# A change to a kernel

A Trainium2 kernel in raw Bass. Each change is traced through the code before it is run; then its result is given, and at the end why.

## The inputs

From the reference program:

~~~python
D_MODEL = 1024
BATCH = 1
SEQ = 1024
DEPTH = 2
GRID_W = 64
CTX_LEN = 256
CONV_WIDTH = 3
D_CONV = 512
N_DIFF_HEADS = 4
DIFF_QK_DIM = 64
DIFF_V_DIM = 128
D_ATTN = N_DIFF_HEADS * DIFF_V_DIM
N_FOURIER_GROUPS = 8
FOURIER_GROUP = D_MODEL // N_FOURIER_GROUPS
D_FF = 4 * D_MODEL
Q_BLOCK = 128
ROPE_BASE = 10000.0
LN_EPS = 1e-6
SUBLN_EPS = 1e-5
DEEPNORM_ALPHA = (2.0 * DEPTH) ** 0.25
DEEPNORM_BETA = (8.0 * DEPTH) ** -0.25
N_EVEN = (DEPTH + 1) // 2
N_ODD = DEPTH // 2
COL_CONV = 3 * D_CONV
COL_Q = N_DIFF_HEADS * 2 * DIFF_QK_DIM
COL_K = N_DIFF_HEADS * 2 * DIFF_QK_DIM
COL_V = D_ATTN
Q0 = COL_CONV
K0 = Q0 + COL_Q
V0 = K0 + COL_K
D_IN = V0 + COL_V
DEPTH_2 = 1
N_META = 16
D_MIX = D_MODEL
D_POOL = D_MIX // 4
POOL_WINDOWS = (2, 4, 8, 16)
POOL_GROUPS = len(POOL_WINDOWS)
POOL_GW = D_POOL // POOL_GROUPS
D_CONV_2 = D_MIX // 4
CONV_K = 31
D_RNN = D_MIX - D_POOL - D_CONV_2
RG_HEADS = 8
RG_HD = D_RNN // RG_HEADS
RG_CONV_K = 4
RG_C = 8.0
D_FF_2 = 4 * D_MODEL
def setup_inputs(seed=0):
    out = dict(first_inputs(seed))
    for name, value in second_inputs(seed + 1).items():
        if name != "x":
            out[name + "_2"] = value
    return out
def setup_inputs(seed=0):
    import zlib
    import numpy as np
    out = dict(_drawn_inputs(seed))
    spreads = {}
    factors = {'ctx': 4.651,
     'ada_b': 4.2,
     'lambda_qk': 8.0,
     'subln_g': 8.0,
     'convb_dw_b_2': 6.079,
     'convb_ln_g_2': 3.813,
     'convb_ln_b_2': 8.0,
     'rg_b_a_2': 31.682,
     'rg_b_x_2': 8.0,
     'pool_scale_2': 3.05}
    for name, (base, spread) in spreads.items():
        noise = np.random.default_rng([zlib.crc32(name.encode()), seed]).standard_normal(out[name].shape)
        drawn = base * np.exp(spread * noise) if base else spread * noise
        out[name] = __import__('jax').numpy.asarray(drawn.astype(out[name].dtype))
    for name, factor in factors.items():
        out[name] = (out[name] * factor).astype(out[name].dtype)
    return out
~~~

## The kernel

This version passes the check below. Parts that the changes do not touch are left out, as marked.

~~~python
import math
from contextlib import ExitStack
import numpy as np
import concourse.bass as bass
from concourse import mybir
P = 128
F32 = mybir.dt.float32
F32R = mybir.dt.float32r
ALU = mybir.AluOpType
ACT = mybir.ActivationFunctionType
AX_X = mybir.AxisListType.X
T = 1024
D = 1024
TT = T // P
KT = D // P
CH = 512
NCH = T // CH
TPC = CH // P
CTX = 256
CTT = CTX // P
D_FF = 4096
# ... lines 22 to 31 left out
META = 16
# ... lines 33 to 38 left out
N_PAGE = 13
# ... lines 40 to 43 left out
PAIRS = D_FF // (2 * P)
# ... lines 45 to 47 left out
STEPS_OF = 4
# ... lines 49 to 54 left out
    start, at, groups = {}, 0, []
# ... lines 56 to 67 left out
        self.sem, self.step, self.of = sem, step, of
        self.count, self.value = 0, {}
    def inc(self, *key):
        self.count += self.step
        if key and key in self.value and self.value[key] != self.count:
            raise ValueError(f"{self.sem} {key} is signalled twice or in another order")
        self.value[key] = self.count
        return self.sem, self.step
    def also(self, *key):
        self.value[key] = self.count
    def at(self, *key):
        if key not in self.value and not self.of.counting:
            raise KeyError(f"{self.sem} {key}")
        return self.sem, self.value.get(key, 0)
    def now(self):
        return self.sem, self.count
# ... lines 84 to 86 left out
    def wait_ge(self, sem, value):
        if value > self.seen.get(id(sem), 0):
            self.seen[id(sem)] = value
            self.engine.wait_ge(sem, value)
# ... lines 91 to 96 left out
    def take(self, on, key, *free, slot=None):
        if slot is None:
            slot = self.n % self.size
            self.n = slot + 1
        for signal, of in self.free[slot]:
            on.wait_ge(*signal.at(*of))
        self.free[slot] = free
        self.where[key] = slot
        return slot
    def of(self, *key):
        return self.where.get(key, 0)
# ... lines 108 to 113 left out
    def __init__(self, pieces, after=None, gate=None, zero=False, size=UNIT, ada=None, att=None,
                 two_phase=None):
        self.pieces, self.after, self.gate, self.zero = pieces, after, gate, zero
        self.size, self.ada, self.att, self.two_phase = size, ada, att, two_phase
        self.spot, self.before, self.left_by = None, [], ()
class Kernel:
# ... lines 120 to 131 left out
    def flag(self, name, step=1):
# ... lines 133 to 137 left out
    def place(self, name, at, shape, dtype=F32):
        return self.nc.alloc_sbuf_tensor_at(name, shape, dtype, offset=self.base + at)
    def allocate(self):
        self.base = (self.nc.sbuf_base + 31) // 32 * 32
        self.col_at, self.col_groups, n_cols = vector_columns()
        at = 0
# ... lines 144 to 155 left out
        self.eps = sb("eps", [P, 3])
        self.small = sb("small", [P, N_SMALL, 16])
# ... lines 158 to 167 left out
        raw_at = at
# ... lines 169 to 172 left out
        u_at = at
# ... lines 174 to 176 left out
        self.H = sb("H", [P, TT, D])
# ... lines 178 to 184 left out
        KB = 1024
        place = self.place
        self.page = place("page", raw_at, [P, N_PAGE, 2, CH])
        self.page_r = place("page_r", raw_at, [P, N_PAGE, 2, CH], F32R)
        self.act_page = place("act_page", r_at, [P, 2 * FB, 2, CH])
# ... lines 190 to 192 left out
        self.ada_land = place("ada_land", self.temp_at + 6 * KB, [P, UNIT])
# ... lines 194 to 238 left out
        assert xc_at + 24 * TM + 32 <= r_at + 44 * KB and self.base + at <= self.nc.sbuf_usable_end, (at, xc_at - r_at)
        half = [P, HALF_K, CH]
        self.pair_raw = [place(f"pair_raw{i}", r_at + (16 + 8 * i) * KB, [P, KT, 2, P]) for i in range(2)]
        self.stash = {(0, 0): place("stash00", r_at + 16 * KB, half), (0, 1): place("stash01", r_at + 24 * KB, half),
                      (1, 0): place("stash10", raw_at + 12 * KB, half), (1, 1): place("stash11", m_at, half)}
        self.row_sum = {"5": place("row_sum5", h_at, [P, 2, HALF_K, CH], F32R),
                        "6": place("row_sum6", h_at + 16 * KB, [P, 2, HALF_K, CH], F32R),
# ... lines 246 to 251 stand in the diff
        self.d_q = dram("d_q", (HEADS, P, T))
        self.d_k = dram("d_k", (HEADS, P, T))
# ... lines 254 to 257 left out
        self.d_h = {name: dram(f"d_h_{name}", (TT, P, D)) for name in TWO_PHASE}
        self.d_act = {name: dram(f"d_act_{name}", (len(PRODUCTS), PAIRS, P, CH)) for name in TWO_PHASE}
        self.banks, self.act_temp, self.stages, self.smalls = Ring(8), Ring(3), Ring(4), Ring(N_SMALL)
# ... lines 261 to 263 left out
        self.up_done, self.down_done = s("up_done"), s("down_done")
        self.gate_turned, self.pe_done, self.ada_taken = s("gate_turned"), s("pe_done"), s("ada_taken")
        self.cc_ok, self.rooted, self.hat_ok = s("cc_ok"), s("rooted"), s("hat_ok")
# ... lines 267 to 269 left out
        self.act_done, self.normed = s("act_done"), s("normed")
        self.ada_row_ok = s("ada_row_ok")
        self.consts_ok, self.cols_ok, self.lam_ok = s("consts_ok"), s("cols_ok"), s("lam_ok")
        self.step, self.measured, self.scaled = s("dve_step"), s("measured"), s("scaled")
        self.ada_x_ok, self.mod_ok, self.lo, self.gated_ok = s("ada_x_ok"), s("mod_ok"), s("lo"), s("gated_ok")
        self.h_added, self.gate_spread = s("h_added"), s("gate_spread")
# ... lines 276 to 289 left out
        self.lambda_in, self.cos_in, self.sin_in, self.conv_read = d("lambda_in"), d("cos_in"), d("sin_in"), d("conv_read")
        self.out_store = [d(f"out_store{i}") for i in range(9)]
        self.h_back = [d(f"h_back{i}") for i in range(TT)]
        self.pair_in = [d(f"pair_in{i}") for i in range(2)]
        self.act_in = [d(f"act_in{i}") for i in range(4)]
        self.even_in = [d(f"even_in{i}") for i in range(STEPS_OF)]
        self.odd_in = [d(f"odd_in{i}") for i in range(STEPS_OF)]
        self.row_g_in, self.row_b_in, self.meta_in = d("row_g_in"), d("row_b_in"), d("meta_in")
        self.gelu_out, self.gelu_back = [d(f"gelu_out{i}") for i in range(3)], [d(f"gelu_back{i}") for i in range(4)]
    def columns(self, name, i=0, n=1):
        at = self.col_at[name] + i
# ... lines 301 to 305 left out
    def plan_units(self):
        a = self.a
        units = []
        def up(w, col):
            v = w[:, col:col + P].rearrange("(k p) m -> p k m", p=P)
            units.append(Unit([(lambda r: r[:].rearrange("p (k m) -> p k m", k=KT), v)]))
        def down(w, row, gate=None):
# ... lines 313 to 353 left out
        def queries(h):
            for half in range(2):
                units.append(Unit(twice(self.d_q, h, 0, half * CH, CH, 0) + twice(self.d_q, h, 1, half * CH, CH, CH),
                                  after=both("q", h), att=("q", h, half)))
        for h in range(HEADS):
# ... lines 359 to 363 left out
            units.append(Unit(twice(self.d_kc, h, 0, 0, CTX, 0) + twice(self.d_kc, h, 1, 0, CTX, CTX) +
                              [(lambda r, h=h: self.V[h % 2][:, T:KEYS].rearrange("p (k n) -> p k n", k=CTT),
                                v[:, TT:TT + CTT, :])],
                              after=[("kc", h), ("v", TT), ("v", TT + 1)], att=("x", h, 0)))
            units.append(Unit([(lambda r: r[:, 0:T].rearrange("p (k n) -> p k n", k=TT), v[:, 0:TT, :])],
                              after=[("v", t) for t in range(TT)], att=("v", h, 0)))
# ... lines 370 to 406 left out
        order, blk_first = {}, {}
# ... lines 408 to 423 left out
        self.first, at = {}, 0
# ... lines 425 to 433 left out
    def place_units(self):
        conv, mix, fout, in2 = (self.first[name] for name in ("conv", "mix", "fout", "in2"))
        slots = dict(zip(range(mix, mix + 8), (0, 1, 2, 3, 4, 0, 1, 2)))
# ... lines 437 to 439 left out
        left = [[] for _ in range(N_PAGE)]
        ring = 0
        for u in self.units:
            if u.two_phase:
                name = u.two_phase[0]
                for page, step in zip((9, 10, 11, 12, 0, 1, 2, 3), (3, 3, 2, 2, 1, 1, 0, 0)):
# ... lines 446 to 452 stand in the diff
                self.place_mlp_unit(u, left)
# ... lines 454 to 518 left out
        u.before = [("product", (name, blk - 1), "6")] if blk and (what, j) == ("u", 1) else left[hi] + (left[lo] if early else [])
        left[hi] = left[lo] = [("done", u.s)]
# ... lines 521 to 523 left out
        u.hi, u.lo = (self.page_r[:, page].rearrange("p a n -> p (a n)") for page in (hi, lo))
# ... lines 525 to 538 left out
    def wait_left(self, on, ends):
        for kind, *of in ends:
            if kind == "done":
                on.wait_ge(*self.free_slot(*of))
            elif kind == "weight":
# ... lines 544 to 551 stand in the diff
                on.wait_ge(*(self.ada_taken if of[0].ada[:2] in ((0, 1), (0, 0)) else self.ada_x_ok).at(*of[0].ada))
            else:
                on.wait_ge(*(self.att_lo.at("w", of[0].s) if of[0].att else self.low_done(of[0].s)))
    def product_done(self, stage, p):
        return self.down_done.at(stage, p, TPC - 1)
def sync_program(k, sp):
    on = Waits(sp)
    a, at = k.a, 0
    for g, used in enumerate(k.col_groups):
        sp.dma_start(k.temp[g][0:used, 0:P], a["vectors"][at:at + used, :]).then_inc(*k.vec_in[g].inc())
        at += used
    for u in k.units:
# ... lines 564 to 571 left out
        for dst, src in u.pieces:
            sp.dma_start(dst(u.raw), src).then_inc(*k.landing(u).inc())
# ... lines 574 to 580 left out
def act_hi(k, act, on, hi, src, *key):
    return act.copy(hi, src).then_inc(*k.hi.inc(*key))
def dve_lo(k, dve, on, lo, src, hi, *key):
    on.wait_ge(*k.hi.at(*key))
    return dve.tensor_tensor(lo, src, hi.bitcast(F32), ALU.subtract).then_inc(*k.lo.inc(*key))
# ... lines 586 to 607 left out
    before = {4: 0, 5: 1, 6: 4, 7: 6}
# ... lines 609 to 640 left out
def dve_mod(k, dve, on, layer, part, conds=1):
# ... lines 642 to 644 left out
    bias = k.columns("ada_b", 48 * layer + KT * part, KT)
# ... lines 646 to 651 left out
    banks = [k.banks.take(on, ("gate", layer, which, i), (k.gate_ok, (layer, which))) for i in range(2)]
# ... lines 653 to 703 left out
def act_root(k, act, on, rows, *key):
    s = k.small[0:rows, k.smalls.of(*key), :]
    on.wait_ge(*k.measured.at(*key))
    act.activation(s[:, 14:15], s[:, 13:14], ACT.Sqrt, bias=k.eps[0:rows, 0:1]).then_inc(*k.rooted.inc(*key))
# ... lines 708 to 727 left out
        banks = [k.banks.take(on, ("ada row", part, half), (k.ada_row_ok, (part, half))) for half in range(2)]
# ... lines 729 to 761 left out
def act_start(k, act, on):
# ... lines 763 to 768 left out
    def hat(t):
        src, dst, _ = token_tile(k, t)
        act_root(k, act, on, P, "x", t)
        scale, bias = scale_bias(k, P, False, "x", t)
        on.wait_ge(*k.scaled.at("x", t))
        act.activation(dst, src, ACT.Identity, bias=bias, scale=scale).then_inc(*k.hat_ok.inc("x", t))
        load(t + 3)
# ... lines 776 to 787 left out
def dve_start(k, dve, on):
# ... lines 789 to 792 left out
    at = 0
# ... lines 794 to 808 left out
    def hat(t):
        src, _, landed = token_tile(k, t)
        on.wait_ge(*landed.at("in"))
        dve_measure(k, dve, on, src, P, D, False, "x", t)
        dve_scale(k, dve, on, P, False, "x", t)
# ... lines 814 to 827 left out
def pe_turn_chunk(k, pe, on, stage, c, src, ready, groups=range(KT), slots=(None,)):
# ... lines 829 to 848 left out
def dve_turn_chunk(k, dve, on, stage, c, between=None):
# ... lines 850 to 955 left out
def act_project(k, act, on):
    on.wait_ge(*k.mod_ok.at(0, 0))
    scale, shift = (lambda i: k.mod[:, 0, 8 + i:9 + i]), (lambda i: k.mod[:, 0, i:i + 1])
    nothing = lambda: None
    def context():
        on.wait_ge(*k.turned.at("ctx", KT // 2 - 1))
        for j in range(KT):
            t = k.act_temp.take(on, ("ctx", j), (k.lo, ("uc", j)))
            v = k.temp[t]
            act.activation(v[:, 0:CTX], k.bank("ctx", j // 2)[:, (j % 2) * CTX:(j % 2 + 1) * CTX], ACT.Identity,
                           bias=k.mod_ctx[:, j:j + 1], scale=k.mod_ctx[:, 8 + j:9 + j]).then_inc(*k.taken.inc("ctx", j))
# ... lines 967 to 1162 left out
    for part, (first, n) in enumerate(SCORE_PARTS):
# ... lines 1164 to 1169 left out
    (first, n), b = T_PARTS[part], T_BANKS[part]
# ... lines 1171 to 1220 left out
    k.banks.n = 6
# ... lines 1222 to 1257 left out
def act_attention(k, act, on):
# ... lines 1259 to 1265 left out
        first, n = T_PARTS[part]
        act_hi(k, act, on, k.PT[i % 2][:, first:first + n, :].rearrange("p k n -> p (k n)"),
               k.psum[:, T_BANKS[part], 0:n * P], "PT", i, part)
    def exponential(i, c):
# ... lines 1270 to 1279 left out
        act.activation(dst[:], score_columns(k, c), ACT.Exp, bias=sm[:, c:c + 1],
                       accum_out=sm[:, 2 + c:3 + c]).then_inc(*k.exp_done.inc(c, i))
    for i in range(len(STEPS) + 4):
# ... lines 1283 to 1302 left out
        if i >= 4:
# ... lines 1304 to 1306 left out
            act.activation(k.temp[3][:, 0:P], k.O[qt // TPC][:, qt % TPC, h * P:(h + 1) * P], ACT.Square,
                           accum_out=k.sumsq[:, qt, h:h + 1]).then_inc(*k.act_done.inc("sumsq", i - 4))
# ... lines 1309 to 1312 left out
    dve.tensor_tensor(k.stage[n][:], k.bank("up", "project", ("conv", CONV_LAST), c), k.cv[1][:, c * CH:(c + 1) * CH],
                      ALU.mult).then_inc(*k.dve_done.inc("conv", CONV_LAST, c))
# ... lines 1315 to 1388 left out
def pe_down_tile(k, pe, on, stage, tt, units, operands, ready, slots=(None, None)):
    banks = [k.banks.take(on, ("down", stage, tt, half), (k.h_added, (stage, tt, half)), slot=slots[half]) for half in range(2)]
# ... lines 1391 to 1403 left out
    for tt in range(2):
# ... lines 1405 to 1408 left out
        for tt in range(2):
# ... lines 1410 to 1429 left out
def pe_conv_tile(k, pe, on, tt, slots=(None, None)):
# ... lines 1431 to 1441 left out
    for tt in range(TT):
        if tt in HEADS_AT:
# ... lines 1444 to 1451 left out
    for tt in range(TT):
# ... lines 1453 to 1458 left out
    act.activation(ss, ss, ACT.Sqrt, bias=k.eps[:, 1:2], scale=1.0 / P).then_inc(*k.rooted.inc("sumsq"))
# ... lines 1460 to 1471 left out
    for tt in range(TT):
        act_boundary(k, act, on, BOUNDARY[0], tt)
def dve_mix_out(k, dve, on):
# ... lines 1475 to 1485 left out
    for tt in range(TT):
# ... lines 1487 to 1499 left out
    ready = lambda tt: on.wait_ge(*k.h_added.at("mix0", tt, 1))
    for tt in range(TT):
# ... lines 1502 to 1506 left out
class Boundary:
    def __init__(self, name, down, rows, rms, scale, shift, from_u, fourier=False):
        self.name, self.down, self.rows, self.rms = name, down, rows, rms
        self.scale, self.shift, self.from_u, self.fourier = scale, shift, from_u, fourier
        self.order = FOLD_ORDER if fourier else tuple(range(TT))
        self.on_pool = TT - 2 if from_u else TT - 1
    @property
# ... lines 1514 to 1520 stand in the diff
    def place(self, k, tt):
        if self.fourier:
            return k.XF[:, tt, :]
        if self.from_u and tt < TPC:
            return k.XHall[:, tt, :]
        return k.XH[tt // TPC][:, tt % TPC, :]
# ... lines 1527 to 1529 left out
        return self.from_u and not self.rows and tt in (5, 7)
    def hat(self, k, tt):
        return (k.dve_hat if self.on_vector(tt) else k.hat_ok).at(self.name, tt)
    def gained(self, k, tt):
        if not self.rows:
            return k.h_added.at(self.down, tt, 1)
        return (k.pool_gained if self.by_pool(tt) else k.dve_gained).at(self.name, tt)
    def place_free(self, k, on, tt):
        if self.held_back(tt):
            on.wait_ge(*k.down_done.at(self.down, TT - 1, 1))
# ... lines 1540 to 1546 stand in the diff
            on.wait_ge(*k.up_done.at(self.down, FB - 1, 0 if self.fourier and tt < TPC else NCH - 1))
        elif self.name == "post0":
# ... lines 1549 to 1553 left out
    def u_free(self, k, on, c):
        if self.from_u:
            on.wait_ge(*k.down_done.at(self.down, TPC - 1 if c == 0 else TT - 1, 1))
        elif self.behind and c == 0:
            on.wait_ge(*k.lo.at("weight", self.behind, STEPS_OF * FIRST_DONE - 1))
            on.wait_ge(*k.folded.at(self.behind, "down", 1, "6", STEPS_OF - 1))
        elif self.behind:
            on.wait_ge(*k.up_done.at(self.behind, "4", PAIRS - 1))
        else:
            on.wait_ge(*k.up_done.at(self.down, FB - 1, c))
# ... lines 1564 to 1584 left out
        pe_turn_chunk(k, pe, on, b.name, 0, [b.place(k, t) for t in range(TPC)], lambda t: on.wait_ge(*b.hat(k, t)),
                      groups)
# ... lines 1587 to 1593 left out
    pe_turn_chunk(k, pe, on, b.name, 1, [b.place(k, t) for t in range(TPC, TT)], lambda t: on.wait_ge(*b.hat(k, t)))
def act_hat(k, act, on, b, t):
    if not b.on_vector(t):
        b.place_free(k, on, t)
        scale, bias = scale_bias(k, P, b.rms, b.name, "pre", t)
# ... lines 1599 to 1601 left out
def act_normed(k, act, on, b, t):
    h = k.H[:, t, :]
    scale, bias = scale_bias(k, P, False, b.name, "post", t)
    on.wait_ge(*k.scaled.at(b.name, "post", t))
    act.activation(h, h, ACT.Identity, bias=bias, scale=scale).then_inc(*k.normed.inc(b.name, t))
def act_last_tile(k, act, on, b, n):
    def roots(which, *tiles):
        for t in tiles:
            act_root(k, act, on, P, b.name, which, t)
    def hats(*tiles):
        for t in tiles:
            act_hat(k, act, on, b, t)
    def units(n):
        for s in b.late_units(k, n):
            act_weights(k, act, on, s)
    if n < TPC:
        roots("post", n)
        if n >= 2:
            roots("pre", n - 2)
        act_normed(k, act, on, b, n)
        return
    if n == TPC:
        hats(0, 1, 2, 3)
    if n == TT - 3:
        act_turn_chunk(k, act, on, b.name, 0, lambda i: b.scale(k, i), lambda i: b.shift(k, i),
                       lambda: b.u_free(k, on, 0))
    roots("post", n)
    if b.by_pool(n):
        act_normed(k, act, on, b, n)
    if n == TT - 2:
        roots("pre", 4)
        hats(4)
        units(1)
    if n == TT - 1:
        roots("pre", 5)
        hats(5)
        roots("pre", 6)
        hats(6)
        roots("pre", 7)
        hats(7)
def act_first_half_rest(k, act, on, b, t):
    act_root(k, act, on, P, b.name, "pre", t)
def act_fold_tile(k, act, on, b, n):
    root = lambda which, at: act_root(k, act, on, P, b.name, which, b.order[at])
    hat = lambda at: act_hat(k, act, on, b, b.order[at])
# ... lines 1647 to 1666 left out
def act_boundary(k, act, on, b, tt):
    def hat(t):
        act_hat(k, act, on, b, t)
# ... lines 1670 to 1711 left out
def dve_gain(k, dve, on, b, t):
    h = k.H[:, t, :]
    mean, scale = k.small[:, k.smalls.of(b.name, "post", t), 12:13], scale_bias(k, P, True, b.name, "post", t)[0]
    on.wait_ge(*k.scaled.at(b.name, "post", t))
    on.wait_ge(*k.row_g_in.at(b.name))
    on.wait_ge(*k.row_b_in.at(b.name))
    dve.scalar_tensor_tensor(h, h, mean, k.row_g[:], ALU.subtract, ALU.mult).then_inc(*k.step.inc())
    on.wait_ge(*k.step.now())
    dve.scalar_tensor_tensor(h, h, scale, k.row_b[:], ALU.mult, ALU.add).then_inc(*k.dve_gained.inc(b.name, t))
def dve_norm_measure(k, dve, on, b, which, t):
    if which == "pre":
        on.wait_ge(*b.gained(k, t))
    else:
        on.wait_ge(*k.h_added.at(b.down, t, 1))
    dve_measure(k, dve, on, k.H[:, t, :], P, D, b.rms if which == "pre" else False, b.name, which, t)
def dve_norm_scale(k, dve, on, b, which, t):
    dve_scale(k, dve, on, P, b.rms if which == "pre" else not b.by_pool(t), b.name, which, t)
def dve_last_tile(k, dve, on, b, n):
    measure = lambda which, t: dve_norm_measure(k, dve, on, b, which, t)
    scale = lambda which, t: dve_norm_scale(k, dve, on, b, which, t)
    def units(n):
        for s in b.late_units(k, n):
            dve_weights(k, dve, on, s)
    measure("post", n)
    if n < TPC:
        if n >= 2:
            measure("pre", n - 2)
        scale("post", n)
        if n >= 2:
            scale("pre", n - 2)
        return
    if n < TT - 2:
        if n == TT - 3:
            dve_turn_chunk(k, dve, on, b.name, 0)
        scale("post", n)
        return
    if n == TT - 2:
        measure("pre", 4)
        scale("post", 6)
        scale("pre", 4)
    else:
        units(1)
        measure("pre", 5)
        scale("post", 7)
        scale("pre", 5)
        dve_gain(k, dve, on, b, 7)
        measure("pre", 6)
        measure("pre", 7)
        scale("pre", 6)
        scale("pre", 7)
def dve_fold_tile(k, dve, on, b, n, add, table):
    measure = lambda which, at: dve_norm_measure(k, dve, on, b, which, b.order[at])
    scale = lambda which, at: dve_norm_scale(k, dve, on, b, which, b.order[at])
# ... lines 1765 to 1797 left out
def dve_boundary(k, dve, on, b, tt):
# ... lines 1799 to 1804 left out
    def hat(t):
        if b.held_back(t) and b.on_vector(t):
            s, bias = scale_bias(k, P, b.rms, b.name, "pre", t)
            b.place_free(k, on, t)
            on.wait_ge(*k.scaled.at(b.name, "pre", t))
            dve.tensor_scalar(b.place(k, t), k.H[:, t, :], s, bias, ALU.mult, ALU.add).then_inc(*k.dve_hat.inc(b.name, t))
# ... lines 1811 to 1848 left out
    hat(TT - 1)
# ... lines 1850 to 1852 left out
def pool_rows(k, pool, b):
    layer, which = b.rows
# ... lines 1855 to 1861 stand in the diff
        on.wait_ge(*k.row_b_in.at(b.name))
        pool.tensor_tensor(h, h, k.row_g[:], ALU.mult).then_inc(*k.pool_step.inc())
# ... lines 1864 to 1901 left out
    at = k.first[name] + 2 * FB * (blk + 1) + j
# ... lines 1903 to 1931 left out
def pe_up_tile(k, pe, on, stage, u, i, c, before, slot=None):
# ... lines 1933 to 1942 left out
    at = k.banks.n
# ... lines 1944 to 1955 left out
    k.banks.n = (at + TPC) % 8
# ... lines 1957 to 2013 left out
    at = ADA_LANDS[e]
# ... lines 2015 to 2029 left out
def act_up_tile(k, act, on, stage, i, c, ada=()):
# ... lines 2031 to 2081 left out
        for tt in range(TPC, TT):
# ... lines 2083 to 2102 left out
    tt = rows * TPC + t
# ... lines 2104 to 2183 left out
        for tt in range(TPC, TT):
# ... lines 2185 to 2245 left out
    at = PAIR_ORDER.index(n) - 1
# ... lines 2247 to 2250 left out
    before = result_before(what, n)
# ... lines 2252 to 2254 left out
    elif what in ("11", "12", "21", "22") and result_slot(what, n) < 6:
# ... lines 2256 to 2264 left out
    k.banks.take(on, (name, p, n), freed, slot=bank)
# ... lines 2266 to 2270 left out
CHAIN_BANKS, OTHER_BANKS = (1, 2, 5, 7), (0, 3, 4, 6)
DOWN_ORDER = ("1", "7", "6", "5", "4", "3", "2") * 2
DOWN_STEPS = len(DOWN_ORDER) * STEPS_OF
def down_act(k, g, part):
    return k.act_page_r[:, 2 * ((g + 2) % 4) + part]
# ... lines 2276 to 2289 left out
def pe_down_product(k, pe, on, name, i, after=None):
    p = DOWN_ORDER[i]
    banks = CHAIN_BANKS if p in CHAIN else OTHER_BANKS
    first, last = p in ("1", "2", "7"), i == len(DOWN_ORDER) - 1
# ... lines 2294 to 2305 left out
    for d in range(2 if last else STEPS_OF):
        for t in range(TPC):
            m = part(d, t)
            if d == STEPS_OF - 1:
                m.then_inc(*k.down_done.inc(name, i, t))
        if d < STEPS_OF - 1:
            m.then_inc(*k.down_done.inc(name, "step", STEPS_OF * i + d))
        else:
            k.down_done.also(name, "step", STEPS_OF * i + d)
    if last:
        for t in range(TPC):
            for d in range(2, STEPS_OF):
                m = part(d, t)
            m.then_inc(*k.down_done.inc(name, i, t))
# ... lines 2320 to 2329 stand in the diff
        pe_up_tile(k, pe, on, stage, ups[i], i, c, before, {(0, 1): 7, (1, 1): 4}.get((i, c)))
        k.freed[ups[i].s] = k.up_done, (stage, i, c)
    for p in ("1", "2", "7"):
        pe_up_product(k, pe, on, name, p, PLAIN)
    for n in range(PLAIN, PAIRS):
        pe_up_product(k, pe, on, name, "6", n)
        if n + 1 < PAIRS:
# ... lines 2337 to 2348 left out
def act_row_sum(k, act, on, name, p, before, part=None):
# ... lines 2350 to 2362 left out
def dve_row_sum(k, dve, on, name, p, part=None):
# ... lines 2364 to 2403 left out
def dve_weight_sums(k, dve, on, name, n, first=True, middle=True, last=True):
# ... lines 2405 to 2430 left out
def act_result(k, act, on, name, what, n):
# ... lines 2432 to 2441 left out
    act.activation(out, out, ACT.Square).then_inc(*k.squared.inc(name, what, n))
# ... lines 2443 to 2465 left out
    wait_result_slot(k, on, name, "S4", n)
    dve.tensor_tensor(s4, c22, s2, ALU.subtract).then_inc(*k.folded.inc(name, "S4", n))
# ... lines 2468 to 2482 stand in the diff
    else:
        on.wait_ge(*(k.odd_in if p in ("2", "3") else k.even_in)[d].at(name, s))
# ... lines 2485 to 2491 left out
def act_down_weight(k, act, on, name, i, d):
# ... lines 2493 to 2495 left out
    else:
        on.wait_ge(*k.folded.at(name, "down", s, p, d))
    if g == DOWN_STEPS - 1:
        on.wait_ge(*k.up_done.at(name, "4", PAIRS - 1))
    elif g >= 2:
        on.wait_ge(*k.down_done.at(name, "step", g - 2))
    else:
        for last in (("1", "2"), ("7", "6"))[g]:
            on.wait_ge(*k.up_done.at(name, last, PAIRS - 1))
# ... lines 2505 to 2511 left out
def dve_down_sums(k, dve, on, name, i, d):
    s = i // len(PRODUCTS)
    for p, e in DOWN_SUMS_AFTER.get((i % len(PRODUCTS), d), ()):
        step = STEPS_OF * len(PRODUCTS) * s + e
# ... lines 2516 to 2523 left out
            dve.tensor_tensor(b11, b12, b11, ALU.subtract).then_inc(*k.folded.inc(name, "down", s, "5", e))
            on.wait_ge(*k.folded.now())
            dve.tensor_tensor(b12, b22, b12, ALU.subtract).then_inc(*k.folded.inc(name, "down", s, "7", e))
# ... lines 2527 to 2532 left out
            dve.tensor_tensor(t2, b22, b11, ALU.subtract).then_inc(*k.folded.inc(name, "down", s, "6", e))
        else:
            wait_rows(k, on, name, "2", s, e)
            on.wait_ge(*k.lo.at("weight", name, step + STEPS_OF * DOWN_ORDER.index("6")))
            dve.tensor_tensor(t2, b21, t2, ALU.subtract).then_inc(*k.folded.inc(name, "down", s, "4", e))
def dve_down_add(k, dve, on, name, i, t):
    tt, cols = down_tile(i, t)
    h = k.H[:, tt, cols * CH:(cols + 1) * CH]
    on.wait_ge(*k.down_done.at(name, i, t))
    earlier = [e for e in range(i) if QUARTER[DOWN_ORDER[e]] == QUARTER[DOWN_ORDER[i]]]
    if earlier:
        on.wait_ge(*k.h_added.at(name, earlier[-1], t))
# ... lines 2545 to 2550 left out
    m.then_inc(*k.h_added.inc(name, i, t))
    if i >= len(PRODUCTS) and DOWN_ORDER[i] in ("4", "2"):
        k.h_added.also(name, tt)
        k.h_added.also((name, BLOCKS - 1), tt, 1)
FIRST_DONE = len(DOWN_ORDER) - 3
def act_pre_square(k, act, on, b, t):
    s = k.small[:, k.smalls.of(b.name, "pre", t), :]
    on.wait_ge(*b.gained(k, t))
    on.wait_ge(*k.act_done.now())
    act.activation(k.ada_land[:], k.H[:, t, :], ACT.Square, scale=D ** -0.5, accum_out=s[:, 13:14]).then_inc(
# ... lines 2561 to 2581 stand in the diff
    copy = lambda p, n: n < PAIRS and act_up_copy(k, act, on, name, p, n)
    result = lambda what, n: n < PAIRS and act_result(k, act, on, name, what, n)
# ... lines 2584 to 2638 left out
    for i in range(len(DOWN_ORDER)):
        for d in range(STEPS_OF):
            if (i, d) == (0, 1):
                act_down_act(k, act, on, name, 2)
            elif (i, d) != (0, 0):
                act_down_act(k, act, on, name, STEPS_OF * i + d + 1)
                act_down_weight(k, act, on, name, i, d)
            if after:
                act_behind_step(k, act, on, after, i, d)
            elif i == FIRST_DONE + 1:
                act_final_square(k, act, on, name, d)
                act_final_root(k, act, on, d)
# ... lines 2651 to 2659 stand in the diff
    for t in range(TPC, TT):
        act_final_square(k, act, on, name, t, 0)
# ... lines 2662 to 2664 left out
def act_final_square(k, act, on, name, tt, half=None):
    cols = slice(0, D) if half is None else slice(half * CH, (half + 1) * CH)
    if half == 1:
        on.wait_ge(*k.h_added.at(name, len(DOWN_ORDER) - 2, tt - TPC))
    else:
        on.wait_ge(*k.h_added.at(name, tt))
    on.wait_ge(*k.act_done.now())
    m = act.activation(k.fold_temp[0][:, cols], k.H[:, tt, cols], ACT.Square, accum_out=final_sums(k, tt, half or 0))
    m.then_inc(*k.act_done.inc("final", tt, half))
    if half == 1:
        on.wait_ge(*k.act_done.now())
        act.activation(final_sums(k, tt, 1), final_sums(k, tt, 1), ACT.Identity, bias=k.eps[:, 0:1],
                       scale=1.0 / D).then_inc(*k.act_done.inc("final rest", tt))
def act_final_root(k, act, on, tt):
    on.wait_ge(*k.act_done.now())
    act.activation(final_sums(k, tt, 2), final_sums(k, tt, 0), ACT.Sqrt,
                   bias=k.eps[:, 0:1] if tt < TPC else final_sums(k, tt, 1), scale=1.0 / D).then_inc(
        *k.rooted.inc("final", tt))
def dve_final(k, dve, on, tt):
    h, scale = k.H[:, tt, :], final_sums(k, tt, 3)
    on.wait_ge(*k.rooted.at("final", tt))
# ... lines 2686 to 2689 left out
def dve_two_phase(k, dve, on, name, before, after=None):
# ... lines 2691 to 2745 left out
    dve_result_sums(k, dve, on, name, PAIRS - 1)
    gate("1", 0, 2)
    gate("1", 0, 3)
    for i in range(len(DOWN_ORDER)):
        for d in range(STEPS_OF):
            if (i, d) == (0, 1):
                dve_down_act(k, dve, on, name, 2)
# ... lines 2753 to 2759 stand in the diff
            if after:
                dve_behind_step(k, dve, on, after, i, d)
            elif 0 <= at < TPC:
                dve_final(k, dve, on, at)
            dve_down_sums(k, dve, on, name, i, d)
# ... lines 2765 to 2776 stand in the diff
        if t:
            dve_final(k, dve, on, TPC + t - 1)
    dve_final(k, dve, on, TT - 1)
def pool_two_phase(k, pool, on, name, before):
    for t in range(TT):
        on.wait_ge(*before.gained(k, t))
        pool.dma_start(k.d_h[name][t], k.H[:, t, :]).then_inc(*k.h_pool[t].inc("spill", name))
    def store(what, n):
# ... lines 2785 to 2787 left out
        pool.dma_start(k.d_act[name][label, n], result(k, what, n)).then_inc(
# ... lines 2789 to 2802 left out
def sync_two_phase(k, sp, on, name, w1, w2):
    for n in range(PLAIN, PAIRS):
# ... lines 2805 to 2812 left out
        sp.dma_start(k.pair_raw[n % 2][:], src).then_inc(*k.pair_in[n % 2].inc(name, n))
    rows = w2.rearrange("(s d n h p) m -> s d h p n m", s=2, d=STEPS_OF, n=2, h=2)
    def evens(s, d):
        if s:
            on.wait_ge(*k.lo.at("weight", name, STEPS_OF * DOWN_ORDER.index("5") + d))
            on.wait_ge(*k.folded.at(name, "down", 0, "6", d))
        else:
            on.wait_ge(*k.up_done.at(name, "2", PAIRS - 1))
        sp.dma_start(k.even_raw[d // 2][:, 2 * (d % 2):2 * (d % 2) + 2, :], rows[s, d, 0]).then_inc(*k.even_in[d].inc(name, s))
    def odds(s, d):
        if s:
            on.wait_ge(*k.lo.at("weight", name, STEPS_OF * DOWN_ORDER.index("2") + d))
        elif d < 2:
            on.wait_ge(*k.up_done.at(name, "4", PAIRS - 1))
        else:
            for what in (("11", "12", "S1"), ("21", "22", "S2", "S4"))[d - 2]:
                on.wait_ge(*result_stored(k, name, what, PAIRS - 1))
            on.wait_ge(*k.folded.at(name, "S4", PAIRS - 1))
            if d == 2:
                on.wait_ge(*result_stored(k, name, "11", PAIRS - 2))
        sp.dma_start(k.page[:, ODD_PAGE[d]:ODD_PAGE[d] + 2].rearrange("p n a m -> p n (a m)"), rows[s, d, 1]).then_inc(
            *k.odd_in[d].inc(name, s))
    def acts(g):
        p = DOWN_ORDER[g // STEPS_OF]
# ... lines 2837 to 2851 stand in the diff
        for t in tiles:
            sp.dma_start(k.H[:, t, :], k.d_h[name][t]).then_inc(*k.h_back[t].inc(name))
    acts(0)
    evens(0, 0)
    evens(0, 1)
# ... lines 2857 to 2878 stand in the diff
            evens(1, d)
        elif i == 7:
            odds(1, d)
# ... lines 2882 to 2893 left out
def dve_odd_fold(k, dve, on, t):
# ... lines 2895 to 2900 left out
    on.wait_ge(*b.hat(k, t))
    on.wait_ge(*b.hat(k, t + ODD_TILES))
# ... lines 2903 to 2991 left out
def y1_parts(k, part, g, half):
# ... lines 2993 to 2998 left out
    down = y[:, 4:512].rearrange("p (n b a) -> p a b n", b=2, a=2)[:, 0, :, ::-1]
    return ((ps[:, 0:2 * n].rearrange("p (a n) -> p a n", a=2), down), (ps[:, 256:512], y[:, 511::-2]),
            (ps[:, 2 * n:2 * n + 2], y[:, 2::-2]))
def act_fourier(k, act, on):
# ... lines 3003 to 3005 left out
    def odds(g):
        on.wait_ge(*k.pe_done.at("odd", g))
        if g == 0:
            on.wait_ge(*k.dve_done.at("even fold", 0, EVEN_TILES - 1))
        act.activation(k.odd_hi[:, g], k.bank("odd", g).rearrange("p (a n) -> p a n", a=2), ACT.Copy,
                       scale=k.mod[:, 1, 8 + g:9 + g]).then_inc(*k.hi.inc("odd", g))
# ... lines 3012 to 3041 left out
def dve_fourier(k, dve, on):
# ... lines 3043 to 3059 left out
    def odds(g):
        on.wait_ge(*k.hi.at("odd", g))
        dve.scalar_tensor_tensor(k.odd_lo[:, g], k.bank("odd", g).rearrange("p (a n) -> p a n", a=2),
                                 k.mod[:, 1, 8 + g:9 + g], k.odd_hi[:, g].bitcast(F32), ALU.mult,
                                 ALU.subtract).then_inc(*k.lo.inc("odd", g))
# ... lines 3065 to 3189 left out
def pe_turn_back(k, pe, on):
    for pair in range(TPC):
        c = pair // 2
        if pair % 2 == 0:
            back = [k.banks.take(on, ("back", c, j), (k.taken, ("z", c, j))) for j in range(2)]
# ... lines 3195 to 3255 left out
def pe_small(k, pe, on, c):
    small = k.unit("small")
# ... lines 3258 to 3773 left out
~~~

## The check

Each version is built for the chip and then run in the instruction-level simulator with its race detector on. The run must end, and the outputs must be finite and agree with the reference within bounds. A version can fail by a data race, a semaphore race, a deadlock, NaN or inf, wrong values, a read of memory that it has not written, or a refusal by the build. The simulator fills memory that was never written with NaN and refuses most reads of bytes that still belong to an earlier tile.

## Change 1, to the kernel above

~~~diff
--- before.py
+++ after.py
@@ -246,6 +246,8 @@
                         "3": place("row_sum3", r_at, [P, 2, HALF_K, CH], F32R)}
         self.even_raw = [place(f"even_raw{i}", u_at + 32 * i * KB, [P, 4, D]) for i in range(2)]
         self.last_weight = place("last_weight", u_at + 56 * KB, [P, 2, 2, CH], F32R)
+        self.act_land = [place("act_land0", raw_at + 32 * KB, [P, 2, CH])] + [
+            place(f"act_land{i}", u_at + (44 + 4 * i) * KB, [P, 2, CH]) for i in (1, 2)]
         self.tee = place("tee", u_at + 16 * KB, [P, SUPER, CH])
         self.psum = self.stack.enter_context(self.nc.psum_tensor("psum", [P, 8, CH], F32))
         dram = lambda name, shape: self.nc.dram_tensor(name, shape, F32, kind="Internal").ap()
@@ -446,7 +448,7 @@
                     left[page] = [("weight", name, DOWN_STEPS - 1 - step)]
                 left[6] = left[7] = [("step", name, DOWN_STEPS - 3)]
                 left[4] = left[5] = [("step", name, DOWN_STEPS - 2)]
-                left[8] = [("up", name, PAIRS - 1)]
+                left[8] = [("act", name, DOWN_STEPS - 1)]
                 continue
             if u.spot:
                 ring = 0
@@ -544,8 +546,8 @@
                 on.wait_ge(*self.lo.at("weight", *of))
             elif kind == "step":
                 on.wait_ge(*self.down_done.at((of[0], BLOCKS - 1), TT - 1, 1))
-            elif kind == "up":
-                on.wait_ge(*self.up_done.at(of[0], "5", of[1]))
+            elif kind == "act":
+                on.wait_ge(*self.lo.at("act", *of))
             elif kind == "product":
                 on.wait_ge(*self.product_done(*of))
             elif of[0].ada:
@@ -1514,7 +1516,7 @@
     def behind(self):
         return self.down[0] if self.down[0] in TWO_PHASE else None
     def by_pool(self, tt):
-        return tt in self.order[:self.on_pool]
+        return tt in self.order[:self.on_pool] and not (self.behind and tt < TPC)
     @property
     def next(self):
         return {"post0": "mlp0", "post2": "mlp1", "pre4": "mlp2"}[self.name]
@@ -1540,7 +1542,7 @@
         elif self.behind and tt < TPC:
             on.wait_ge(*k.lo.at("weight", self.behind, STEPS_OF * (FIRST_DONE + 1) - 1))
         elif self.behind and tt < TT - 2:
-            on.wait_ge(*k.up_done.at(self.behind, "4", PAIRS - 1))
+            on.wait_ge(*k.lo.at("act", self.behind, DOWN_STEPS - 1))
         elif self.behind:
             on.wait_ge(*k.down_done.at(self.down, TT - 1, 1))
         elif not self.from_u:
@@ -1855,7 +1857,7 @@
     pool.dma_start(k.row_g[:], k.a["ln_g"][layer, which].partition_broadcast(P)).then_inc(*k.row_g_in.inc(b.name))
     pool.dma_start(k.row_b[:], k.a["ln_b"][layer, which].partition_broadcast(P)).then_inc(*k.row_b_in.inc(b.name))
 def pool_boundary(k, pool, on, b):
-    for t in b.order[:b.on_pool]:
+    for t in filter(b.by_pool, b.order):
         h = k.H[:, t, :]
         on.wait_ge(*k.normed.at(b.name, t))
         on.wait_ge(*k.row_g_in.at(b.name))
@@ -2320,10 +2322,11 @@
             k.down_done.also((name, BLOCKS - 1), TPC + t, 1)
             if after and t == 1:
                 pe_turn_chunk(k, pe, on, after.name, 0, [after.place(k, e) for e in range(TPC)],
-                              lambda e: on.wait_ge(*after.hat(k, e)), slots=CHAIN_BANKS)
+                              lambda e: on.wait_ge(*after.hat(k, e)), slots=CHAIN_BANKS + OTHER_BANKS[0:2] + CHAIN_BANKS[0:2])
 def pe_two_phase(k, pe, on, name, before, after=None):
     stage = (name, 0)
     ups = [mlp_unit(k, name, 0, "u", j) for j in range(FB)]
+    k.banks.n = 1
     for i, c in up_order(0):
         if (i, c) == (FB - 1, 0):
             pe_boundary_rest(k, pe, on, before)
@@ -2468,15 +2471,22 @@
 def down_pairs(g):
     first = SUPER * (g // (DOWN_STEPS // 2)) + 2 * (g % STEPS_OF)
     return first, first + 1
+def down_act_raw(k, g):
+    return k.act_page[:, 2 * ((g + 2) % 4) + 1] if g < 4 else k.act_land[(g - 4) % 3][:]
+def down_act_free(k, on, name, g):
+    if g >= 4:
+        on.wait_ge(*k.down_done.at(name, "step", g - 4))
 def act_down_act(k, act, on, name, g):
     if g >= DOWN_STEPS:
         return
     on.wait_ge(*k.act_in[g % 4].at(name, g))
-    act_hi(k, act, on, down_act(k, g, 0), k.act_page[:, 2 * ((g + 2) % 4) + 1], "act", name, g)
+    down_act_free(k, on, name, g)
+    act_hi(k, act, on, down_act(k, g, 0), down_act_raw(k, g), "act", name, g)
 def dve_down_act(k, dve, on, name, g):
     if g >= DOWN_STEPS:
         return
-    dve_lo(k, dve, on, down_act(k, g, 1), k.act_page[:, 2 * ((g + 2) % 4) + 1], down_act(k, g, 0), "act", name, g)
+    down_act_free(k, on, name, g)
+    dve_lo(k, dve, on, down_act(k, g, 1), down_act_raw(k, g), down_act(k, g, 0), "act", name, g)
 def wait_rows(k, on, name, p, s, d):
     if name in GATE_OF:
         on.wait_ge(*k.folded.at(name, "gate", p, s, d))
@@ -2561,21 +2571,36 @@
         *k.act_done.inc("pre", b.name, t))
     on.wait_ge(*k.act_done.now())
     act.activation(s[:, 14:15], s[:, 13:14], ACT.Sqrt, bias=k.eps[:, 0:1]).then_inc(*k.rooted.inc(b.name, "pre", t))
+def act_post_stats(k, act, on, b, t):
+    s, h = k.small[:, k.smalls.of(b.name, "post", t), :], k.H[:, t, :]
+    on.wait_ge(*k.h_added.at(b.down, t, 1))
+    on.wait_ge(*k.act_done.now())
+    act.activation(k.ada_land[:], h, ACT.Identity, scale=1.0 / D, accum_out=s[:, 12:13]).then_inc(
+        *k.act_done.inc("mean", b.name, t))
+    on.wait_ge(*k.act_done.now())
+    act.activation(s[:, 14:15], s[:, 12:13], ACT.Copy, scale=-1.0).then_inc(*k.act_done.inc("less", b.name, t))
+    on.wait_ge(*k.act_done.now())
+    act.activation(k.ada_land[:], h, ACT.Square, bias=s[:, 14:15], accum_out=s[:, 13:14]).then_inc(
+        *k.act_done.inc("post", b.name, t))
+    on.wait_ge(*k.act_done.now())
+    act.activation(s[:, 14:15], s[:, 13:14], ACT.Sqrt, bias=k.eps[:, 0:1], scale=1.0 / D).then_inc(
+        *k.rooted.inc(b.name, "post", t))
 def act_behind_step(k, act, on, b, i, d):
-    if i == FIRST_DONE + 1:
-        act_root(k, act, on, P, b.name, "post", d)
-        act_normed(k, act, on, b, d)
-    t = STEPS_OF * (i - FIRST_DONE - 1) + d - 2
-    if 0 <= t < TPC:
-        act_pre_square(k, act, on, b, t)
+    at = STEPS_OF * (i - FIRST_DONE - 1) + d
+    if 0 <= at - 1 < TPC:
+        act_post_stats(k, act, on, b, at - 1)
+    if 0 <= at - 4 < TPC:
+        act_pre_square(k, act, on, b, at - 4)
 def dve_behind_step(k, dve, on, b, i, d):
-    if i == FIRST_DONE + 1:
-        dve_norm_measure(k, dve, on, b, "post", d)
-        dve_norm_scale(k, dve, on, b, "post", d)
-        k.smalls.take(on, (b.name, "pre", d))
-    t = STEPS_OF * (i - FIRST_DONE - 1) + d - 3
-    if 0 <= t < TPC:
-        dve_norm_scale(k, dve, on, b, "pre", t)
+    at = STEPS_OF * (i - FIRST_DONE - 1) + d
+    if 0 <= at < TPC:
+        k.smalls.take(on, (b.name, "post", at))
+        k.smalls.take(on, (b.name, "pre", at))
+    if 0 <= at - 2 < TPC:
+        dve_norm_scale(k, dve, on, b, "post", at - 2)
+        dve_gain(k, dve, on, b, at - 2)
+    if 0 <= at - 5 < TPC:
+        dve_norm_scale(k, dve, on, b, "pre", at - 5)
 def act_two_phase(k, act, on, name, before, after=None):
     row = lambda p, *part: act_row_sum(k, act, on, name, p, before, *part)
     op = lambda p, n: n < PAIRS and act_up_weight(k, act, on, name, p, n)
@@ -2651,9 +2676,9 @@
     if after:
         act_weights(k, act, on, k.first["in2"])
         for t in range(TPC, TT):
+            act_last_tile(k, act, on, after, t)
             if t == TPC + 1:
                 act_weights(k, act, on, k.first["in2"] + 1)
-            act_last_tile(k, act, on, after, t)
         return
     for t in range(TPC, TT):
         act_final_square(k, act, on, name, t, 1)
@@ -2753,7 +2778,7 @@
             elif (i, d) != (0, 0):
                 dve_down_act(k, dve, on, name, STEPS_OF * i + d + 1)
                 dve_down_weight(k, dve, on, name, i, d)
-            if d == 0 and i:
+            if i and d == (2 if i == 1 else 0):
                 for t in range(TPC):
                     dve_down_add(k, dve, on, name, i - 1, t)
             at = STEPS_OF * (i - FIRST_DONE - 1) + d - 1
@@ -2765,12 +2790,13 @@
             if i in (5, 6):
                 gate("17"[i - 5], 1, d)
     if after:
+        dve_norm_scale(k, dve, on, after, "pre", TPC - 1)
         dve_weights(k, dve, on, k.first["in2"])
         for t in range(TPC):
             dve_down_add(k, dve, on, name, len(DOWN_ORDER) - 1, t)
+            dve_last_tile(k, dve, on, after, TPC + t)
             if t == 1:
                 dve_weights(k, dve, on, k.first["in2"] + 1)
-            dve_last_tile(k, dve, on, after, TPC + t)
         return
     for t in range(TPC):
         dve_down_add(k, dve, on, name, len(DOWN_ORDER) - 1, t)
@@ -2837,15 +2863,17 @@
         what = {label: of for of, label in STORED_AS.items()}[p]
         for n in down_pairs(g):
             on.wait_ge(*result_stored(k, name, what, n))
-        if g >= 4:
-            on.wait_ge(*k.down_done.at(name, "step", g - 4))
+        if g >= 7:
+            on.wait_ge(*k.lo.at("act", name, g - 3))
+        elif g >= 4:
+            on.wait_ge(*k.up_done.at(name, "5" if g == 4 else "4", PAIRS - 1))
         elif g >= 2:
             on.wait_ge(*k.up_done.at(name, "3", PAIRS - 1))
         else:
             on.wait_ge(*k.lo.at("op", name, "4", PAIRS - 2 + g))
             on.wait_ge(*k.lo.at("op", name, "3", PAIRS - 2 + g))
         first = down_pairs(g)[0]
-        sp.dma_start(k.act_page[:, 2 * ((g + 2) % 4) + 1], k.d_act[name][int(p) - 1, first:first + 2].rearrange(
+        sp.dma_start(down_act_raw(k, g), k.d_act[name][int(p) - 1, first:first + 2].rearrange(
             "n p t -> p n t")).then_inc(*k.act_in[g % 4].inc(name, g))
     def back(*tiles):
         on.wait_ge(*k.up_done.at(name, "5", PAIRS - 1))
@@ -2857,22 +2885,14 @@
     acts(1)
     evens(0, 2)
     evens(0, 3)
-    acts(2)
-    acts(3)
-    odds(0, 0)
-    odds(0, 1)
-    acts(4)
-    back(4, 5)
-    acts(5)
-    odds(0, 2)
-    back(6, 7)
-    acts(6)
-    odds(0, 3)
-    acts(7)
-    back(0, 1)
-    acts(8)
-    back(2, 3)
-    for g in range(9, DOWN_STEPS):
+    for g in (4, 5, 6, 2, 3):
+        acts(g)
+    for d in range(STEPS_OF):
+        odds(0, d)
+    for g, t in ((7, 4), (8, 6), (9, 0), (10, 2)):
+        back(t, t + 1)
+        acts(g)
+    for g in range(11, DOWN_STEPS):
         acts(g)
         i, d = g // STEPS_OF, g % STEPS_OF
         if i == 4:
~~~

### Trace

1. The hunks in order.
 - allocate: adds `act_land`, with 0 at raw_at+32K and 1, 2 at u_at+48K and u_at+52K, 4 KiB each (2·512·4).
 - place_units: page 8 is left by ("act", name, 55) instead of ("up", ...); `wait_left` maps "act" to `lo.at("act", ...)`.
 - by_pool excludes tt<4 behind a two-phase layer; place_free waits on `lo "act"` 55; pool_boundary filters by by_pool.
 - pe: 8 slots for the turn of chunk 0, and `k.banks.n = 1`.
 - `down_act_raw` and `down_act_free` are added.
 - act_post_stats is added; the behind steps are re-timed on ACT and DVE.
 - Tail order: last_tile moves before the second in2 unit; the down add of i=1 moves to d=2.
 - sync: the acts waits and the issue order change.

2. Landing sizes. A page is 2·512·4 = 4 KiB, so raw_at+32K is page 8, and 13 pages fill 52 KiB. `even_raw` 0 and 1 are [P,4,1024], 16 KiB each, at u_at+0 and u_at+32K, so even_raw1 covers 32..48K. `tee` starts at 16K; SUPER is used as `SUPER*(g//28)+2*(g%4)`, so SUPER is 8 and tee is 16 KiB, 16..32K. `last_weight` at 56K is 8 KiB, 56..64K. act_land1 at 48..52K and act_land2 at 52..56K fit the gap exactly.

3. Who owned u_at+48..56K before? The u buffer holds the operands of the up products. Loads g=5 and 6 wait `up_done "4" PAIRS-1`, and g=4 waits `up_done "5"`. Old uses of u ended at up_done "4" for last_weight (`g == DOWN_STEPS-1` waits up_done "4"), and `u_free` with behind and c=1 waits the same. So u's upper part is free after product 4. Even_raw waits only for up_done "2". Loads 5 and 6 close on the wait for "4".

4. Page 8 for g=4 waits up_done "5" PAIRS-1. The old plan released page 8 to in2 at `up_done "5"`, so the same event frees it. Later users are units whose left[8] is now the lo of act 55. Landing 0 is used by g=4,7,...,55, as (55-4)%3 = 0, so 55 is its last user. dve_lo reads the raw, and the lo increment waits hi, so it covers the ACT read too.

5. Reuse of a landing. g=7 goes to landing 0 after `lo act 4` (g-3); g=8 after lo 5. That closes both the read and the overwrite. For g<4 the raw is the act_page part itself, with lo written over raw in place as before.
 Destination of hi and lo: `down_act(k,g,0)` is page 2((g+2)%4). Its previous matmul reader is step g-4, and `down_act_free` waits `down_done "step" g-4` on both ACT and DVE. "step" keys exist for all d through `inc` or `also`. For i=13, last: d=0,1 signal step 52, 53, then d==3 never occurs in range(2). Waits reach g-4 ≤ 51, so they exist.

6. Is act_in semaphore reuse safe? act_in[g%4]: load g+4 is issued after lo act g+1 (the wait is g'-3 = g+1), which follows the lo of g on DVE in order. For g=4: act_in[0] was waited on for g=0 by ACT; is load 4 issued before g=0 is consumed? Sync order is acts 0, 1, evens, then 4, 5, 6, 2, 3. act_in[0] is at 16 for g=0; load 4 waits up_done "5" and raises it to 32. ACT's wait for g=0 is at least 16. If load 0 were not complete when load 4 was issued, the two would share the semaphore.

7. Could load 4's partial increments meet ACT's wait for g=0? Load 0 waits only `lo op 4`, `lo op 3` and result_stored. Load 4 waits up_done "5" plus the stored results for product DOWN_ORDER[1] = "7". Nothing in the sync program waits for act_in[0]=16 or for hi/lo of act 0. The old code had g≥4 wait down_done step g-4, which implied that act 0 was consumed. The new g=4 wait is `up_done "5"`, which is the PE's last product of "5".
 For g=5: act_in[1] with load 1, wait up_done "4"; for g=6: act_in[2], issued BEFORE load 2 in the new order (4,5,6,2,3).

8. The g=6 order settles the matter more sharply. `inc(name, g)` counts in issue order: load 6 is issued first, so act_in[2] key 6 = base+16 and key 2 = base+32. ACT waits act 2 at base+32, meaning both have landed, and key 6 at base+16 is then already seen. Is that a fault? Loads 6 and 2 are in flight together on one semaphore. The wait for 32 requires both DMAs in full, so the data is right. ACT's consumption order is act 2 first at 32, then act 6, skipped as seen. So nothing waits on the intermediate 16.

9. The same test for acts 0 and 4 on act_in[0]: ACT waits 16 for g=0. Load 4 may be issued before that wait. The Trainium skill's DMA page says two DMAs in flight sharing a semaphore can pass a wait by the other's increments. Does up_done "5" PAIRS-1 imply load 0 complete? Waits near the end: evens(0) waits up_done "2", g=2 waits "3", the odds with d < 2 wait "4", and back waits "5". The chain `g >= 2` in act_down_weight for g=0,1 waits on up products, not the reverse. The printed sequence of ACT puts `act_down_act(0)` and (1) before the loop in left-out lines.
 The PE may depend on them only if the last up products need ACT or DVE work issued after act_down_act(0). Load 0 needs `lo op "3"` PAIRS-2; product "4" or "5" at PAIRS-1 may take operands made after act 0 on ACT. The lines 2584 to 2638 are left out, so the order is not settled.

10. Is load 4 ordered through evens? Sync issues evens(0,0..1), acts(1), evens(0,2..3) before acts(4); issue gives no completion. act 0 overwrites page 4/5 of act_page, freed by `lo op` at PAIRS-2, so its data could be split early. Load 5 after "4" has a like question for act 1.
 Load 3 and load 7 on act_in[3]: load 7 waits lo act 4, which follows lo act 3 on DVE. Load 8 waits lo 5, past lo 4 on act_in[0]. Closed.

11. Deadlock in sync order: 4, 5, 6 wait up_done 4 or 5; loads 2 and 3 come after, odds after those. back(4,5) before acts(7) waits up_done "5". The H rows 4 and 5 are needed by adds of super-step 1, or for TPC-based tiles; the adds for i=0 moved to i=1, d=2. With d=2 at i=1, g=6 or 7 is being split: DVE does dve_down_act(7) (4·1+2+1) before the add, so needs load 7, which waits lo act 4 (done at (0,3)) and back(4,5). back(6,7) precedes acts(8), needed at (1,3). If the add at (1,2) needs h_back of tiles whose back comes after acts(8), sync's load 8 waits lo act 5, issued at (1,0): no cycle. h_back 0..3 before acts 9 and 10 waits lo 6 and lo 7, both issued by (1,2) before the add. No cycle.

12. Behind stats. With at = 4(i-11-1)+d: FIRST_DONE is 11, so i=12 gives at 0..3 and i=13 gives 4..7. DVE takes smalls at 0..3; ACT stats t=at-1 run at 1..4; DVE scale and gain t=at-2 at 2..5; ACT pre t=at-4 at 4..7; DVE pre scale t=at-5 at 5..7 gives t=0..2, and t=3 is the added tail call. ACT's add source: `h_added.at(b.down,t,1)` via `also((name, BLOCKS - 1), tt, 1)`, set at i≥7 for "4" or "2". DOWN_ORDER[11] is "4", added at i=12, d=0, before at=0's stats. Tiles t<4 are complete there.
 Does ACT write smalls before DVE's take of the old slot clears? h_added at i=12, d=0 precedes the take for at=t. ACT's slot write follows no signal after `take` t≥1. DVE's take does not protect ACT's queue: ACT at t=1 could run early. The old slot's users are an earlier boundary, long finished on the whole chain.

13. dve_gain for t<4 needs row_g_in, loaded by the pool; `gained` returns dve_gained as by_pool is false. dve_norm_scale uses `not by_pool` = rms True, so column 12 is the mean as stored; act_post_stats writes sum(h/D) to 12 and root to 14. Square with bias −mean gives the variance sum, scaled 1/D. dve_scale reads 14 after `rooted`. Consistent. The operand ada_land is freed by act_done order.

14. PE slots: groups 8 listed, CHAIN_BANKS (1,2,5,7), (0,3), (1,2). OTHER_BANKS hold the last "2" product, with t=0,1 in banks 0 and 3, added by DVE. The turn happens after t==1; take waits the bank's free signal, h_added. In `dve_last_tile` the turn of chunk 0 runs at n=5, after adds 0 and 1. ACT's turn at n=5 too. No cycle is seen. Banks 1,2 reuse waits `taken`.

15. Forecast. The riskiest access is load 4 or 5 sharing act_in[0] or [1] with load 0 or 1, no printed wait ordering its issue after ACT's wait; the left-out lines of ACT may order it through up products 4 and 5. Load 6 ahead of load 2 makes no wrong wait for ACT, yet two unordered DMAs raise one semaphore with value 16 unused. ACT's part in the last up products makes ordering of 0 and 1 plausible but unproven. Every buffer and value check closes; a semaphore race is the leading failure.

Verdict before the run: it fails with a semaphore race (chance of passing: 60 in 100).

### Result

The version failed with a semaphore race.

~~~text
SemaphoreRace: SP (I-27910) increments semaphore 213:act_in1 from 16 to 32 and is not ordered after Activation (I-18119)'s wait for it >= 16, which can be met by SP (I-27900) (incremented it to 16) and also by this update: on hardware the wait may pass after either.
~~~

## Trying a fix

Steps 9 and 10 found this: SP I-27910 is load 5, raising 213:act_in1 from 16 to 32, unordered after Activation I-18119's wait for load 1 (SP I-27900). Loads 4 and 5 need `hi` of acts 0 and 1; load 6 precedes load 2, both counted by the wait.

~~~diff
--- before.py
+++ after.py
@@ -2868,4 +2868,6 @@
         elif g >= 4:
             on.wait_ge(*k.up_done.at(name, "5" if g == 4 else "4", PAIRS - 1))
+            if g < 6:
+                on.wait_ge(*k.hi.at("act", name, g - 4))
         elif g >= 2:
             on.wait_ge(*k.up_done.at(name, "3", PAIRS - 1))
~~~

The `hi` increment follows ACT's `act_in` wait, so loads 4 and 5 are now issued after the waits for loads 0 and 1. Loads from 7 on already wait for a later `lo`. The new risk is a deadlock, since loads 2 and 3 stand behind these waits, but acts 0 and 1 are likely split before act 2 is needed. A data race in the landings or in the new statistics may still be hidden. Chance of passing: 74 in 100.

The patched version passed the check.

The run confirms that the patched version builds, ends and agrees with the reference in the simulator; it was not run on a chip. The forecast guessed at left-out lines for the split of acts 0 and 1, and no deadlock arose. The patch cures the fault. It gives up issuing load 5 before the split of act 1, and loads 6, 2 and 3 and the odd rows queue behind it. No run tested load 4's wait alone.

## Why change 1 failed

An increment that a wait does not count is safe when it is ordered after that wait, or after the increments that the wait counted. The race message reports that the first order is missing. The second is missing too: no line printed in the sync program makes SP wait for load 1 to land before it issues load 5. The Trainium skill's DMA page gives the reason for the rule: each engine that takes part in a DMA posts its own +1, so two DMAs in flight on one semaphore can meet a wait early.

Before the change, `down_done.at(name, "step", g - 4)` protected these loads, since step g-4 can complete only after split g-4. If both loads are in flight on a chip, ACT's wait could pass before load 1 has fully landed, and the split would read stale bytes where load 1 writes; that overlap was not run on a chip.

The trace in hindsight. The verdict named the right fault, although its stated chance of passing, 60 in 100, leaned the other way. Steps 6, 7 and 9 decided it. The result settles step 10's doubt about "a like question for act 1": no unprinted line orders that pair. As to load 4, of which step 9 asked, the message names `act_in1` alone.

Step 8's account of loads 6 and 2 holds, and the patched version keeps that order. Only its opening, "The g=6 order settles the matter more sharply", is false: that pair is harmless and settles nothing about loads 4 and 5.

Steps 7, 9 and 15 rested on left-out Activation lines. Steps 12 and 14 reasoned about unprinted lines; the patched version keeps those parts and passes.

To carry over. When a DMA load's wait on its earlier consumer is replaced by one that only frees a new buffer, check whether the load still shares a completion semaphore with a load whose wait the old line had ordered.
